# A change to a kernel

A Trainium2 kernel in Tile. Each change is traced through the code before it is run; then its result is given, and at the end why.

## The inputs

From the reference program:

~~~python
D_MODEL = 1024
BATCH = 1
SEQ = 512
DEPTH = 1
HEAD_DIM = 64
MIX_WIDTH = D_MODEL
ATTN_WIDTH = MIX_WIDTH // 2
ATTN_Q_HEADS = ATTN_WIDTH // HEAD_DIM
ATTN_KV_HEADS = 2
KV_WIDTH = ATTN_KV_HEADS * HEAD_DIM
WINDOW = 128
ATTN_BLOCK = 128
RWKV_WIDTH = MIX_WIDTH // 4
RWKV_HEADS = RWKV_WIDTH // HEAD_DIM
DECAY_LORA = 64
ICLR_LORA = 64
RWKV_LN_EPS = 64e-5
GLA_VAL_WIDTH = MIX_WIDTH // 4
GLA_HEADS = 4
GLA_VAL_DIM = GLA_VAL_WIDTH // GLA_HEADS
GLA_KEY_WIDTH = GLA_VAL_WIDTH // 2
GLA_KEY_DIM = GLA_KEY_WIDTH // GLA_HEADS
GLA_GATE_LORA = 16
GLA_GATE_NORMALIZER = 16.0
GLA_CHUNK = 64
IN_SPLITS = (ATTN_WIDTH, KV_WIDTH, KV_WIDTH, ATTN_WIDTH,
             3 * RWKV_WIDTH, RWKV_WIDTH,
             GLA_KEY_WIDTH, GLA_KEY_WIDTH, GLA_VAL_WIDTH, GLA_VAL_WIDTH)
IN_WIDTH = 2 * ATTN_WIDTH + 2 * KV_WIDTH + 4 * RWKV_WIDTH + 2 * GLA_KEY_WIDTH + 2 * GLA_VAL_WIDTH
NORM_EPS = 1e-6
DEPTH_2 = 2
N_META = 16
BLOCK_Q = 128
ROPE_THETA = 10000.0
RMS_EPS = 1e-6
def setup_inputs(seed=0):
    out = dict(first_inputs(seed))
    for name, value in second_inputs(seed + 1).items():
        if name != "x":
            out[name + "_2"] = value
    return out
def setup_inputs(seed=0):
    import zlib
    import numpy as np
    out = dict(_drawn_inputs(seed))
    spreads = {}
    factors = {'attn_sinks': 4.357,
     'rwkv_mu_w': 8.0,
     'rwkv_a0': 4.001,
     'rwkv_k_k': 5.165,
     'rwkv_k_a': 2.887,
     'rwkv_ln_w': 3.394,
     'rwkv_ln_b': 4.687,
     'gla_gk_b': 3.448,
     'gla_norm_w': 3.373,
     'da_lambda_q1_2': 8.0,
     'da_subln_2': 3.265,
     'dsa_norm_2': 4.327,
     'dsa_idx_k_norm_2': 5.623,
     'ffn_norm_2': 2.877,
     'ffn_conv_b_2': 2.923}
    for name, (base, spread) in spreads.items():
        noise = np.random.default_rng([zlib.crc32(name.encode()), seed]).standard_normal(out[name].shape)
        drawn = base * np.exp(spread * noise) if base else spread * noise
        out[name] = __import__('jax').numpy.asarray(drawn.astype(out[name].dtype))
    for name, factor in factors.items():
        out[name] = (out[name] * factor).astype(out[name].dtype)
    return out
~~~

## The kernel

This version passes the check below. Parts that the changes do not touch are left out, as marked.

~~~python
import math
from contextlib import ExitStack
import numpy as np
import concourse.bass as bass
import concourse.tile as tile
from concourse import mybir
F32 = mybir.dt.float32
F32R = mybir.dt.float32r
BF16 = mybir.dt.bfloat16
AF = mybir.ActivationFunctionType
OP = mybir.AluOpType
AX = mybir.AxisListType
PSUM = bass.MemoryType.PSUM
P = 128
D = 1024
KT = 8
L = 512
NM = 16
T = L + NM
TH = T // 2
F = 2816
FT = F // P
NEG = -1.0e30
QT = [(0, 16, 16)] + [(16 + P * i, P, 16 + P * (i + 1)) for i in range(4)]
TB = [(P * i, min(P, T - P * i)) for i in range(5)]
VECS = [("ada_b", 24), ("norm_pre", 8), ("norm_post", 8), ("mu_rkv", 6), ("mu_w", 8), ("mu_a", 8),
# ... lines 27 to 29 left out
VOFF = {}
# ... lines 31 to 34 left out
NV = _o
FIRST = (2, 0, 4, 3, 1, 5)
class Kern:
    def __init__(self, tc, I, out, dbg=None):
        self.tc, self.nc, self.I, self.out, self.dbg = tc, tc.nc, I, out, dbg or {}
        self.n = 0
    def tap(self, name, t):
        if name in self.dbg:
            self.nc.sync.dma_start(self.dbg[name], t)
    def nm(self, s):
        self.n += 1
        return f"{s}_{self.n}"
    def t(self, tag, shape, dtype=F32, bufs=None, pool=None):
        pool = pool or self.tp
        kw = {"bufs": bufs} if bufs is not None else {}
        return pool.tile(list(shape), dtype, name=self.nm(tag), tag=tag, **kw)
    def vec(self, name, i, rows=slice(0, P)):
        o = VOFF[name] + i
        return self.vecs[rows, o:o + 1]
    def wraw(self):
        return self.t("wraw", [P, KT, P], pool=self.wp, bufs=self.wraw_bufs)
    def wload(self, src, m, k0=0, kt=KT, cols=P):
        w = self.wraw()
        self.nc.sync.dma_start(w[:, :kt, :cols], src[m, :, k0:k0 + kt, :cols])
        return w[:, :kt, :cols]
    def wsplit(self, w, m=P, kt=KT, eng=None, own=False):
        hi, lo = (self.r4([P, KT, P], F32R) if own else
                  self.t(n, [P, KT, P], F32R, pool=self.wp, bufs=b) for n, b in (("whi", self.whi_bufs), ("wlo", self.wlo_bufs)))
        self.nc.scalar.copy(hi[:, :kt, :m], w)
        (eng or self.nc.vector).tensor_tensor(lo[:, :kt, :m], w, hi[:, :kt, :m].bitcast(F32), op=OP.subtract)
        return hi, lo
    def mm3(self, ps, w, x, m=P, halves=((0, TH), (TH, TH)), start=True, stop=True, kt=KT, ks=None):
        nc = self.nc
        whi, wlo = w
        for k in ks or range(kt):
            xh, xl = x[k]
            for j, (a, b) in enumerate(((whi, xh), (whi, xl), (wlo, xh))):
                for h, (o, n) in enumerate(halves):
                    nc.tensor.matmul(ps[:m, h, :n], a[:, k, :m], b[:, o:o + n],
                                     start=start and k == 0 and j == 0,
                                     stop=stop and k == kt - 1 and j == 2)
    def mmtile(self):
        return self.t("mm", [P, 2, 512], pool=self.ps, bufs=2)
    def attile(self):
        return self.t("at", [P, 2, 512], pool=self.ps, bufs=2)
    def split(self, src, hi, lo):
        self.nc.scalar.copy(hi, src)
        self.nc.vector.tensor_tensor(lo, src, hi.bitcast(F32), op=OP.subtract)
    def token_sums(self, sq, tb=TB):
        ps = self.attile()
        for i, (o, n) in enumerate(tb):
            self.nc.tensor.matmul(ps[:n, 0, i:i + 1], sq[:, o:o + n], self.ones[:sq.shape[0], 0:1], start=True, stop=True)
        return ps
    def rsqrt_tok(self, ps, n, scale, eps):
        nc = self.nc
        ms = self.t("small", [P, 8], bufs=6)
        nc.gpsimd.memset(ms, 1.0)
        if self.tail:
            nc.vector.tensor_scalar(ms[:, :n - 1], ps[:, 0, :n - 1], scale, eps, op0=OP.mult, op1=OP.add)
            nc.vector.tensor_scalar(ms[:16, n - 1:n], ps[:16, 0, n - 1:n], scale, eps, op0=OP.mult, op1=OP.add)
        else:
            nc.vector.tensor_scalar(ms[:, :n], ps[:, 0, :n], scale, eps, op0=OP.mult, op1=OP.add)
        rs = self.t("small", [P, 8], bufs=6)
        nc.gpsimd.tensor_tensor(rs[:, :n], ms[:, :n], self.mhalf[:, :n], op=OP.pow)
        return rs
    def bcast_tok(self, rs, tb=TB):
        ps = self.attile()
        nc = self.nc
        for i, (o, n) in enumerate(tb):
            for h in range(2):
                a, b = max(o, h * TH), min(o + n, (h + 1) * TH)
                if a < b:
                    nc.tensor.matmul(ps[:, h, a - h * TH:b - h * TH], rs[:n, i:i + 1].to_broadcast([n, P]),
                                     self.ident[:n, a - o:b - o], start=True, stop=True)
        return ps
    def entry(self, x, name=None, off=0):
        nc = self.nc
        parts, acc = [], []
        def tile(k):
            if name:
                g = self.vec(name, off + k)
                hi, lo = self.htile(), self.htile()
                nc.scalar.activation(hi, x[k], AF.Copy, scale=g)
                nc.vector.scalar_tensor_tensor(lo, x[k], g, hi.bitcast(F32), op0=OP.mult, op1=OP.subtract)
                parts.append((hi, lo))
            if not acc:
                acc.append(self.t("acc", [P, T], bufs=1, pool=self.sp))
                nc.scalar.activation(acc[0], x[k], AF.Square)
            else:
                sq = self.tmp()
                nc.scalar.activation(sq, x[k], AF.Square)
                nc.vector.tensor_tensor(acc[0], acc[0], sq, op=OP.add)
        def finish():
            ps = self.rsqrt_sums(acc[0], 1.0 / D, 1e-6)
            rsb = self.t("rsb", [P, T], bufs=1, pool=self.sp)
            nc.scalar.copy(self.v2(rsb), ps[:, :, :TH])
            return parts, rsb
        return tile, finish
    def htile(self):
        return self.t("h", [P, T], F32R, bufs=16)
    def rsqrt_sums(self, sq, scale, eps):
        self.tail = True
        return self.bcast_tok(self.rsqrt_tok(self.token_sums(sq), 5, scale, eps))
    @staticmethod
    def v2(ap):
        return ap.rearrange("p (a b) -> p a b", a=2)
    def r2(self, n=L):
        return self.t("r2", [P, 516], bufs=self.r2_bufs, pool=self.bp)[:, :n]
    def r4(self, shape, dtype=F32):
        return self.t("r4", shape, dtype, bufs=self.r4_bufs, pool=self.bp)
    def b2(self, n=L):
        return self.t("b2", [P, L], bufs=self.b2_bufs, pool=self.bp)[:, :n]
    def s2(self, n=L):
        return self.t("s2", [P, L], bufs=self.s2_bufs, pool=self.bp)[:, :n]
    def pj(self):
        return self.t("pj", [P, L], bufs=2, pool=self.ps)
    def rp(self):
        return self.t("rp", [P, L], bufs=3, pool=self.ps)
    def gb(self):
        return self.t("gb", [P, L], bufs=1, pool=self.ps)
    def sb(self):
        return self.t("sb", [P, L], bufs=2, pool=self.ps)
    def proj1(self, m):
        ps = self.pj()
        self.mm3(ps[:, None, :], self.wsplit(self.wload(self.I["w_in"], m)), self.h1, halves=((0, L),))
        return ps
    def rsqrt1(self, sq, scale, eps, n, psum, guard=False):
        nc = self.nc
        sq = sq if isinstance(sq, list) else [sq]
        rhs = self.ones[:, 0:1] if n == 1 else self.blk2
        ps = psum()[:, :4 * n].rearrange("p (a b) -> p a b", b=n)
        for i in range(4):
            for j, t in enumerate(sq):
                nc.tensor.matmul(ps[:, i], t[:, i * P:(i + 1) * P], rhs, start=j == 0, stop=j == len(sq) - 1)
        r = self.t("sm1", [P, 4, 2], bufs=4, pool=self.bp)[:, :, :n]
        if guard:
            nc.vector.tensor_scalar(r, ps, eps, None, op0=OP.max)
        else:
            nc.vector.tensor_scalar(r, ps, scale, eps, op0=OP.mult, op1=OP.add)
        nc.gpsimd.tensor_tensor(r, r, self.mhalf[:, :4 * n].rearrange("p (a b) -> p a b", b=n), op=OP.pow)
        ps = psum()
        m = P // n
        for j in range(n):
            for i in range(4):
                nc.tensor.matmul(ps[j * m:(j + 1) * m, i * P:(i + 1) * P],
                                 r[:, i, j:j + 1].to_broadcast([P, m]), self.ident, start=True, stop=True)
        return ps
    def gate2(self, m):
        ps = self.proj1(m)
        g = self.t("gt", [P, L], bufs=4, pool=self.bp)
        self.nc.scalar.activation(g, ps, AF.Tanh, scale=0.5)
        self.nc.vector.scalar_tensor_tensor(g, g, 1.0, ps, op0=OP.add, op1=OP.mult)
        return g
    def ada(self, m, cact):
        w = self.wraw().rearrange("p a b -> p (a b)")
        self.nc.sync.dma_start(w, self.I["ada_wT"][m])
        col = self.t("ada", [P, 1], bufs=2, pool=self.bp)
        self.nc.vector.scalar_tensor_tensor(w, w, 1.0, cact, op0=OP.mult, op1=OP.mult, accum_out=col)
        return col
    def prepare(self, x):
        nc, I = self.nc, self.I
        V = nc.vector
        sc = lambda n, w: self.t(n, [P, w], bufs=1, pool=self.bp)
        cact, th = self.r4([P, D]), self.r4([P, D])
        nc.scalar.dma_start(cact, I["c"].to_broadcast([P, D]))
        nc.scalar.activation(th, cact, AF.Tanh, scale=0.5)
        V.scalar_tensor_tensor(cact, th, 1.0, cact, op0=OP.add, op1=OP.mult)
        V.tensor_scalar(cact, cact, 0.5, None, op0=OP.mult)
        xs = [t[:, NM:] for t in x]
        acc = self.b2()
        for k in range(KT):
            sq = self.b2() if k else acc
            nc.scalar.activation(sq, xs[k], AF.Square)
            if k:
                V.tensor_tensor(acc, acc, sq, op=OP.add)
        scale, shift, self.gate = sc("scale", 8), sc("shift", 8), sc("gate", 8)
        b1 = sc("b1", 8)
        V.tensor_scalar(b1, self.vecs[:, VOFF["ada_b"] + 8:VOFF["ada_b"] + 16], 1.0, None, op0=OP.add)
        self.h1, self.first = [], []
        rsb = self.b2()
        nc.scalar.copy(rsb, self.rsqrt1(acc, 1.0 / D, 1e-6, 1, self.sb))
        for k in range(KT + 1):
            if k < KT:
                s, b = scale[:, k:k + 1], shift[:, k:k + 1]
                V.tensor_scalar(s, self.ada(8 + k, cact), b1[:, k:k + 1], self.vec("norm_pre", k), op0=OP.add,
                                op1=OP.mult)
                V.tensor_scalar(b, self.ada(k, cact), self.vec("ada_b", k), None, op0=OP.add)
                (nc.gpsimd if k % 2 else V).tensor_tensor(xs[k], xs[k], rsb, op=OP.mult)
                nc.scalar.activation(xs[k], xs[k], AF.Identity, scale=s, bias=b)
            if k < 6:
                w = self.wload(I["w_in"], FIRST[k])
                self.first.append(self.wsplit(w, own=k < 4, eng=nc.gpsimd if k < 4 else V))
            if k:
                hi, lo = self.htile(), self.htile()
                self.split(xs[k - 1], hi[:, :L], lo[:, :L])
                self.h1.append((hi, lo))
        self.cact = cact
    def gates(self):
        for k in range(KT):
            self.nc.vector.tensor_scalar(self.gate[:, k:k + 1], self.ada(16 + k, self.cact), self.vec("ada_b", 16 + k),
                                         self.vec("norm_post", k), op0=OP.add, op1=OP.mult)
    def rwkv(self, out):
        nc, I = self.nc, self.I
        A, V = nc.scalar.activation, nc.vector
        c0 = math.exp(-0.5)
        col = lambda n, w: self.t(n, [P, w], bufs=1, pool=self.bp)
        half = col("half", 4)
        V.tensor_scalar(half[:, 0:2], self.vecs[:, VOFF["w0"]:VOFF["w0"] + 2], 0.5, None, op0=OP.mult)
        V.tensor_scalar(half[:, 2:4], self.vecs[:, VOFF["a0"]:VOFF["a0"] + 2], 0.5, None, op0=OP.mult)
# ... lines 244 to 246 left out
        pss = [self.rp(), self.rp(), self.rp(), self.pj(), self.pj(), self.sb()]
        for k in range(KT):
            for ps, w in zip(pss, self.first):
                self.mm3(ps[:, None, :], w, self.h1, halves=((0, L),), ks=(k,))
        for m, ps in zip(FIRST, pss):
            zt = self.r2(1 + L)
            nc.gpsimd.memset(zt[:, 0:1], 0.0)
            nc.scalar.copy(zt[:, 1:], ps)
            if m < 4:
                d = self.r2()
            else:
                d = self.t("vz", [P, 64 + L], bufs=2, pool=self.bp)
                nc.gpsimd.memset(d[:, :64], 0.0)
                d = d[:, 64:]
            V.tensor_tensor(d, zt[:, 0:L], zt[:, 1:], op=OP.subtract)
            V.scalar_tensor_tensor(d, d, self.vec("mu_rkv", m), zt[:, 1:], op0=OP.mult, op1=OP.add)
            z[m] = d
        raw = self.wload(I["lora"], 0)
        mu = self.wraw()
        for j, n in enumerate(("mu_w", "mu_a")):
            m = self.vecs[:, VOFF[n]:VOFF[n] + 8]
            V.tensor_tensor(mu[:, :, 64 * j:64 * j + 64], raw[:, :, 64 * j:64 * j + 64],
                            m[:, :, None].to_broadcast([P, KT, 64]), op=OP.mult)
        V.tensor_tensor(raw, raw, mu, op=OP.subtract)
        pl = [self.pj(), self.pj()]
        for ps, w in zip(pl, (raw, mu)):
            self.mm3(ps[:, None, :], self.wsplit(w), self.h1, halves=((0, L),))
        lora = self.r2()
        nc.scalar.copy(lora, pl[0])
        V.tensor_tensor(lora[:, 1:], lora[:, 1:], pl[1][:, :L - 1], op=OP.add)
        A(lora[:64], lora[:64], AF.Tanh)
        wl = self.r2(3 * P)
        nc.scalar.dma_start(wl[:64, :2 * P], I["w2"])
        nc.scalar.dma_start(wl[64:, :2 * P], I["a2"])
        self.gk2 = wl[:16, 2 * P:]
        nc.scalar.dma_start(self.gk2, I["gk2"])
        gate = [self.gate2(m) for m in (6, 7)]
        self.gates()
        yield
        bonus, AR, BK, G = [], [], [], []
        GM = {}
        for hp in range(2):
            r, k, v = z[hp], z[2 + hp], z[4 + hp]
            pz = [self.rp(), self.rp()]
            for j in range(2):
                s = slice(64 * j, 64 * j + 64)
                nc.tensor.matmul(pz[j], wl[s, hp * P:(hp + 1) * P], lora[s], start=True, stop=True)
            sg, a = self.r2(), self.r2()
            A(sg, pz[0], AF.Tanh, scale=0.5, bias=half[:, hp:hp + 1])
            A(a, pz[1], AF.Tanh, scale=0.5, bias=half[:, 2 + hp:3 + hp])
            V.tensor_scalar(sg, sg, 0.5, 0.5, op0=OP.mult, op1=OP.add)
            V.tensor_scalar(a, a, 0.5, 0.5, op0=OP.mult, op1=OP.add)
            cs, cm = self.r2(), self.r2()
            V.tensor_tensor_scan(cs, self.rmask, sg, 0.0, op0=OP.mult, op1=OP.add)
            V.tensor_tensor(cm, cs, sg, op=OP.subtract)
            A(cm, cm, AF.Exp, scale=-c0)
            eL, emL = sg, self.r2()
            A(eL, cs, AF.Exp, scale=-c0)
            A(emL, cs, AF.Exp, scale=c0)
            g8 = self.t("g8", [P, 8], bufs=2, pool=self.bp)
            V.tensor_copy(g8, eL[:, 63::64])
            G.append(g8)
            sq = cs
            A(sq, k, AF.Square, scale=self.vec("k_k", hp))
            rk = self.rsqrt1(sq, None, 1e-24, 2, self.rp, guard=True)
            kk = self.r2()
            V.scalar_tensor_tensor(kk, k, self.vec("k_k", hp), rk, op0=OP.mult, op1=OP.mult)
            ar = self.t("ar", [P, 1088], bufs=2, pool=self.bp)
            nc.gpsimd.memset(ar[:, :64], 0.0)
            arv = ar[:, 64:].rearrange("p (c j t) -> p c j t", c=8, j=2)
            bk = self.r4([P, 8, 2, 64])
            w3 = lambda t: t.rearrange("p (c t) -> p c t", c=8)
            ob, ok = (0, 1) if hp == 0 else (1, 0)
            V.tensor_tensor(arv[:, :, 0], w3(kk), w3(cm), op=OP.mult)
            nc.gpsimd.tensor_tensor(kk, kk, a, op=OP.mult)
            V.tensor_tensor(bk[:, :, ob], w3(kk), w3(emL), op=OP.mult)
            V.tensor_scalar(a, a, self.vec("k_a", hp), oka[:, hp:hp + 1], op0=OP.mult, op1=OP.add)
            k2 = kk
            nc.gpsimd.tensor_tensor(k2, k, a, op=OP.mult)
            V.tensor_tensor(bk[:, :, ok], w3(k2), w3(emL), op=OP.mult)
            V.tensor_tensor(arv[:, :, 1], w3(r), w3(eL), op=OP.mult)
            V.scalar_tensor_tensor(r, r, self.vec("r_k", hp), k2, op0=OP.mult, op1=OP.mult)
            pb = self.rp()
            nc.tensor.matmul(pb, self.blk128, r, start=True, stop=True)
            V.tensor_tensor(out[hp], v, pb, op=OP.mult)
            bonus.append(out[hp])
            for q in range(2):
                for hh in range(2):
                    ps = self.rp()
                    s = slice(64 * hh, 64 * hh + 64)
                    for c in range(4):
                        cc = 4 * q + c
                        nc.tensor.matmul(ps[:, c * P:(c + 1) * P], bk[s, cc], ar[s, 64 + cc * P:64 + cc * P + P],
                                         start=True, stop=True)
                    if q == 0:
                        GM[hp, hh] = self.r4([P, 8, P])
                    V.tensor_tensor(GM[hp, hh][:, 4 * q:4 * q + 4], ps.rearrange("p (c t) -> p c t", c=4),
                                    self.gmask[:, None, :].to_broadcast([P, 4, P]), op=OP.mult)
            V.tensor_tensor(bk.rearrange("p c j t -> p c (j t)"), bk.rearrange("p c j t -> p c (j t)"),
                            g8[:, :, None].to_broadcast([P, 8, P]), op=OP.mult)
            AR.append(ar)
            BK.append(bk)
            yield
        md = self.dp.tile([4, 64, 8, 64], F32, name="md", tag="md")
        Db = self.r2().rearrange("p (i s t) -> p i s t", i=2, s=16)
        for j, (hp, hh) in enumerate(GM):
            nc.sync.dma_start(md[j], GM[hp, hh][64 * hp:64 * hp + 64, :, 0:64])
        for j in range(4):
            src = md[j]
            for b in range(4):
                ap = bass.AP(tensor=src.tensor, offset=src.offset + 16 * b * 513, ap=[[64, 8], [512, 16], [1, 16]])
                nc.sync.dma_start(Db[32 * j + 8 * b:32 * j + 8 * b + 8, 0], ap)
        xd = self.r2().rearrange("p (i s t) -> p i s t", i=2, s=16)
        X16, tmp = xd[:, 0], Db[:, 1]
        nc.sync.dma_start(X16, I["i16"].rearrange("p (s t) -> p s t", s=16))
        for j in range(15, 0, -1):
            n = 16 - j
            V.tensor_tensor(tmp[:, :j, :n], Db[:, 0, :j, j:j + 1].to_broadcast([P, j, n]),
                            X16[:, j:j + 1, j:].to_broadcast([P, j, n]), op=OP.mult)
            V.tensor_tensor(X16[:, :j, j:], X16[:, :j, j:], tmp[:, :j, :n], op=OP.subtract)
        V.tensor_copy(xd[:, 1], X16.rearrange("p s t -> p t s"))
        xdd = self.dp.tile([P, 2, 16, 16], F32, name="xdd", tag="xdd")
# ... lines 369 to 372 left out
        X, XT = half8(), half8()
        for i, ts in enumerate((X, XT)):
            for hh in range(2):
                nc.gpsimd.memset(ts[hh], 0.0)
                for hp in range(2):
                    for b in range(4):
# ... lines 379 to 386 left out
        for hp in range(2):
            uv = self.r4([P, 8, 2, 64])
            vz = bass.AP(tensor=z[4 + hp].tensor, offset=z[4 + hp].offset - 64, ap=[list(z[4 + hp].ap[0]), [1, 64 + L]])
            for q in range(2):
                f = four()
                for c in range(4):
                    o = 64 * (4 * q + c)
                    if hp == 0:
                        nc.tensor.transpose(f[:, c], vz[:, o:o + P], self.ident)
                    else:
                        nc.tensor.transpose(f[:64, c], vz[:, o + 64:o + P], self.ident)
                nc.scalar.copy(uv[kap[hp], 4 * q:4 * q + 4].rearrange("p c h t -> p c (h t)"), f[kap[hp]])
            UV.append(uv)
        at = self.r4([P, 8, P])
        for hp in range(2):
            for q in range(2):
                f = four()
                for c in range(4):
                    o = 64 + (4 * q + c) * P
                    if hp == 0:
                        nc.tensor.transpose(f[:64, c], AR[hp][:, o:o + 64], self.ident)
                    else:
                        nc.tensor.transpose(f[:, c], AR[hp][:, o - 64:o + 64], self.ident)
                nc.scalar.copy(at[hps[hp], 4 * q:4 * q + 4], f[hps[hp]])
        for hp in range(2):
            bt = self.r4([P, 8, P])
            for q in range(2):
                f = four()
# ... lines 415 to 419 left out
        def small(f, hh):
            v = eight()
            for c in range(8):
                for hp in range(2):
                    lhsT, rhs = f(hp, c)
                    nc.tensor.matmul(v[hps[hp], c], lhsT, rhs, start=True, stop=True)
            return v
# ... lines 427 to 434 left out
        for hh in range(2):
            ps = small(lambda hp, c: (X[hh][hps[hp], c], Yt[hh][hps[hp], c]), hh)
            ps2 = small(lambda hp, c: (Yt[hh][hps[hp], c], X[hh][hps[hp], c]), hh)
            V.tensor_tensor(XT[hh], XT[hh], ps, op=OP.subtract)
            V.tensor_tensor(X[hh], X[hh], ps2, op=OP.subtract)
        Y2 = half8()
        lo, hi = [slice(64 * hp, 64 * hp + 32) for hp in range(2)], [slice(64 * hp + 32, 64 * hp + 64) for hp in range(2)]
# ... lines 442 to 469 left out
        S = self.r4([P, 8, 2, 64])
# ... lines 471 to 517 left out
    def gla(self, out):
        nc, I = self.nc, self.I
        A, V = nc.scalar.activation, nc.vector
        ps = self.pj()
# ... lines 522 to 525 left out
        A(q, self.proj1(8), AF.Copy, scale=32 ** -0.5)
# ... lines 527 to 531 left out
        A(az, pz, AF.Abs, bias=b)
        V.tensor_scalar(mz, pz, b, 0.0, op0=OP.add, op1=OP.min)
        A(az, az, AF.Exp, scale=-1.0)
        A(az, az, AF.Ln, bias=1.0)
        V.tensor_tensor(az, az, mz, op=OP.subtract)
        nb = mz
        V.tensor_tensor_scan(nb, self.rmask, az, 0.0, op0=OP.mult, op1=OP.add)
        eg, eb = self.b2(), self.b2()
        i16 = 1.0 / 16
        A(eg, az, AF.Exp, scale=-i16)
        A(eb, nb, AF.Exp, scale=-i16)
# ... lines 543 to 546 left out
        V.tensor_tensor(qe, q, eb, op=OP.mult)
        yield
        def tokens(t, dst):
            ps = self.gb()
            for i in range(4):
                nc.tensor.transpose(ps[:, i * P:(i + 1) * P], t[:, i * P:(i + 1) * P], self.ident)
            nc.scalar.copy(dst, ps.rearrange("p (a b) -> p a b", a=4))
        tk = self.dp.tile([4, P, 3, P], F32, name="tk", tag="tk")
        for j, t in enumerate((k, eg, q)):
            d = self.b2().rearrange("p (a b) -> p a b", a=4)
            tokens(t, d)
            nc.sync.dma_start(tk[:, :, j, :].rearrange("a p d -> p a d"), d)
        blk = []
        for j in range(3):
# ... lines 561 to 565 left out
            blk.append(t.rearrange("p (i d) -> p i d", i=16))
        V.tensor_tensor(w3(ke), w3(nb), w3(nb)[:, :, 63:64].to_broadcast([P, 8, 64]), op=OP.subtract)
        A(ke, ke, AF.Exp, scale=i16)
        V.tensor_tensor(ke, k, ke, op=OP.mult)
        lev = []
        for n in (32, 16):
            t = self.b2()
            t3, nb3 = (a.rearrange("p (c t) -> p c t", t=2 * n) for a in (t, nb))
            C = L // (2 * n)
            V.tensor_tensor(t3, nb3, nb3[:, :, n - 1:n].to_broadcast([P, C, 2 * n]), op=OP.subtract)
            A(t3[:, :, :n], t3[:, :, :n], AF.Exp, scale=i16)
            A(t3[:, :, n:], t3[:, :, n:], AF.Exp, scale=-i16)
# ... lines 578 to 585 left out
        for hp in range(2):
# ... lines 587 to 589 left out
            tokens(v, vtok[hp])
        gate = [self.gate2(12 + hp) for hp in range(2)]
        yield
        kb, gb, qb = blk
        Ab = self.b2(256)
        nc.gpsimd.memset(Ab, 0.0)
        fa, fb = (self.b2().rearrange("p (i d) -> p i d", i=16) for _ in range(2))
        cur = kb
        for d in range(16):
            if d:
                nxt = fa if d % 2 else fb
                V.tensor_tensor(nxt[:, d:], cur[:, d - 1:15], gb[:, d:], op=OP.mult)
                cur = nxt
            pr = self.b2().rearrange("p (i d) -> p i d", i=16)
            nc.gpsimd.tensor_tensor(pr[:, d:], cur[:, d:], qb[:, d:], op=OP.mult)
            V.tensor_reduce(Ab[:, d:16 * (15 - d) + 16:17], pr[:, d:], axis=AX.X, op=OP.add)
        ad = self.dp.tile([P, 256], F32, name="ad", tag="ad")
        nc.sync.dma_start(ad, Ab)
        yield
        AT = [self.b2().rearrange("p (h a t) -> p h a t", h=2, a=4) for _ in range(2)]
        for hb in range(2):
            nc.gpsimd.memset(AT[hb], 0.0)
            for hh in range(2):
                p3 = self.gb()[:, :256].rearrange("p (a t) -> p a t", a=4)
# ... lines 614 to 634 left out
        S = self.b2().rearrange("p (c t) -> p c t", c=8)
# ... lines 636 to 669 left out
    def swa(self, out):
        nc, I = self.nc, self.I
        A, V = nc.scalar.activation, nc.vector
        k = self.s2()
        nc.scalar.copy(k, self.proj1(18))
        vT = out[3]
        nc.scalar.copy(vT, self.proj1(19))
        vt = self.s2().rearrange("p (a b) -> p a b", a=4)
        ps = self.sb()
        for i in range(4):
            nc.tensor.transpose(ps[:, i * P:(i + 1) * P], vT[:, i * P:(i + 1) * P], self.ident)
        nc.scalar.copy(vt, ps.rearrange("p (a b) -> p a b", a=4))
        sink = self.t("sink", [P, 8], bufs=1, pool=self.bp)
        nc.scalar.dma_start(sink, I["sinks"].to_broadcast([P, 8]))
        def scores(j, n):
            if n == 0:
                q[j] = out[j]
                A(q[j], self.proj1(14 + j), AF.Copy, scale=0.125)
                g[j] = self.gate2(20 + j)
            k0 = max(0, n - 1) * P
            w = (n + 1) * P - k0
            p = self.s2().rearrange("p (a b) -> p a b", a=2)
            for g2 in range(2):
                ps = self.sb()
                s = slice(64 * g2, 64 * g2 + 64)
                h = j + 4 * g2
                nc.tensor.matmul(ps[:, :w], q[j][s, n * P:(n + 1) * P], k[s, k0:k0 + w], start=True, stop=True)
                V.scalar_tensor_tensor(p[:, g2, :w], self.dist[:, 256 - w:], -(2.0 ** -(h + 1.0)), ps[:, :w],
                                       op0=OP.mult, op1=OP.add)
            sm = self.t("sm8", [P, 8], bufs=4, pool=self.bp)
            V.tensor_reduce(sm[:, 0:2], p[:, :, :w], axis=AX.X, op=OP.max)
            V.tensor_tensor(sm[:, 0:2], sm[:, 0:2], sink[:, j::4], op=OP.max)
            V.tensor_tensor(sm[:, 2:4], sink[:, j::4], sm[:, 0:2], op=OP.subtract)
            V.tensor_scalar(sm[:, 0:2], sm[:, 0:2], -1.0, None, op0=OP.mult)
            A(sm[:, 2:4], sm[:, 2:4], AF.Exp)
            for g2 in range(2):
                A(p[:, g2, :w], p[:, g2, :w], AF.Exp, bias=sm[:, g2:g2 + 1], accum_out=sm[:, 4 + g2:5 + g2])
            V.tensor_tensor(sm[:, 2:4], sm[:, 2:4], sm[:, 4:6], op=OP.add)
            V.reciprocal(sm[:, 2:4], sm[:, 2:4])
            for g2 in range(2):
                V.tensor_scalar(p[:, g2, :w], p[:, g2, :w], sm[:, 2 + g2:3 + g2], None, op0=OP.mult)
            return p, k0, w
        def values(j, n, p, k0, w):
            nk = w // P
            pt = self.sb()[:, :2 * w].rearrange("p (a b) -> p a b", b=P)
# ... lines 715 to 720 left out
            for g2 in range(2):
                s = slice(64 * g2, 64 * g2 + 64)
                for b in range(nk):
                    nc.tensor.matmul(po[s, :P], vt[:, k0 // P + b, s], pT[:, g2 * nk + b], start=b == 0, stop=b == nk - 1)
            r = slice(n * P, (n + 1) * P)
            V.scalar_tensor_tensor(out[j][:, r], g[j][:, r], 0.5, po[:, :P], op0=OP.mult, op1=OP.mult)
        q, g, last = {}, {}, None
        for j in range(4):
            for n in range(4):
                now = (j, n, *scores(j, n))
                if last:
                    values(*last)
                last = now
                yield
        values(*last)
    def first_block(self, x):
        nc, I = self.nc, self.I
        ctx = ExitStack()
        self.wraw_bufs, self.whi_bufs, self.wlo_bufs = 3, 2, 2
        self.wp = ctx.enter_context(self.tc.tile_pool(name="weights1", bufs=1))
        self.r2_bufs, self.r4_bufs, self.b2_bufs, self.s2_bufs = 12, 10, 12, 7
        self.bp = ctx.enter_context(self.tc.tile_pool(name="b1", bufs=1))
        self.dp = ctx.enter_context(self.tc.tile_pool(name="scratch", bufs=1, space=bass.MemoryType.DRAM))
        self.ps = ctx.enter_context(self.tc.tile_pool(name="psum1", bufs=1, space=PSUM))
        for k in range(KT):
            nc.sync.dma_start(x[k][:, NM:], I["xT"][k * P:(k + 1) * P])
        c = lambda n, w: (lambda t: (nc.scalar.dma_start(t, I[n]), t)[1])(self.t(n, [P, w], bufs=1, pool=self.bp))
        self.prepare(x)
        self.rmask, self.blk2, self.blk128, self.dist = c("rmask", L), c("blk2", 2), c("blk128", P), c("dist", 256)
        self.gmask, self.m16 = c("gmask", P), c("m16", 64)
        if "h1" in self.dbg:
            for k in range(KT):
                nc.sync.dma_start(self.dbg["h1"][k * P:(k + 1) * P], self.h1[k][0][:, :L].bitcast(F32))
        outs = [t[:, NM:] for t in x]
        for _ in self.rwkv(outs[4:6]):
            pass
        steps = [iter(self.gla(outs[6:8])), iter(self.swa(outs[:4]))]
        for i in [0, 1, 1] * 8:
            next(steps[i], None)
# ... lines 760 to 762 left out
        parts = []
        for j, o in enumerate(outs):
            if "yc" in self.dbg:
                nc.sync.dma_start(self.dbg["yc"][j * P:(j + 1) * P], o)
# ... lines 767 to 769 left out
        y = []
        for m in range(KT):
            ps = self.pj()
            self.mm3(ps[:, None, :], self.wsplit(self.wload(I["w_out"], m)), parts, halves=((0, L),))
            t = self.r2()
            nc.scalar.copy(t, ps)
            sq = self.b2()
            nc.scalar.activation(sq, ps, AF.Square)
            if m:
                nc.vector.tensor_tensor(acc, acc, sq, op=OP.add)
            else:
                acc = sq
            y.append(t)
            nc.scalar.dma_start(x[m], I["xTm"][m * P:(m + 1) * P])
        rsb = self.rsqrt1(acc, 1.0 / D, 1e-6, 1, self.sb)
        for m in range(KT):
            nc.vector.scalar_tensor_tensor(y[m], y[m], self.gate[:, m:m + 1], rsb, op0=OP.mult, op1=OP.mult)
            nc.vector.tensor_tensor(x[m][:, NM:], x[m][:, NM:], y[m], op=OP.add)
        ctx.close()
    def rope(self, ps, out):
        nc = self.nc
        raw = self.tmp()
        rot = self.tmp()
        nc.scalar.copy(self.v2(raw), ps[:, :, :TH])
        for b in range(4):
            nc.sync.dma_start(rot[32 * b:32 * b + 32], raw[32 * (b ^ 1):32 * (b ^ 1) + 32])
        nc.vector.tensor_tensor(self.v2(out), ps[:, :, :TH], self.v2(self.cos), op=OP.mult)
        nc.vector.tensor_tensor(rot, rot, self.sin, op=OP.mult)
        nc.vector.tensor_tensor(out, out, rot, op=OP.add)
    def tmp(self):
        return self.t("tmp", [P, T], bufs=4, pool=self.sp)
    def stacked(self, t, dup):
        nc = self.nc
        raw = self.t("dup", [P, 2, T], bufs=1, pool=self.ap)
        hs = [slice(0, 64), slice(64, P)]
        for c, s in enumerate(hs):
            for o in hs:
                nc.sync.dma_start(raw[o, c], t[s])
        if dup:
            hi, lo = (self.ks() for _ in range(2))
            nc.scalar.copy(hi, raw)
            nc.vector.tensor_tensor(lo, raw, hi.bitcast(F32), op=OP.subtract)
            return hi, lo
        hi = self.t("qs", [P, 2, T], F32R, bufs=2, pool=self.ap)
        nc.scalar.activation(hi, raw, AF.Copy, scale=0.125)
        for c, s in enumerate(hs):
            o = hs[1 - c]
            nc.vector.scalar_tensor_tensor(hi[o, c], raw[o, c], 0.125, hi[o, c].bitcast(F32), op0=OP.mult,
                                           op1=OP.subtract)
        return hi
    def ks(self):
        return self.t("ks", [P, 2, T], F32R, bufs=4, pool=self.ap)
    def rope_tables(self, rsb):
        nc = self.nc
        nc.vector.tensor_tensor(self.cos, self.cos, rsb, op=OP.mult)
        nc.vector.tensor_tensor(self.sin, self.sin, rsb, op=OP.mult)
    def head_proj(self, W, h, hx, rsb, o, eng=None):
        raws = [self.wload(W, 8 * j + h) for j in range(3)]
        res = [o, self.t("tk", [P, T], bufs=self.ahead, pool=self.ap), self.t("tv", [P, T], bufs=self.ahead, pool=self.ap)]
        for j in range(3):
            ps = self.mmtile()
            self.mm3(ps, self.wsplit(raws[j], eng=eng), hx)
            if j < 2:
                self.rope(ps, res[j])
            else:
                self.nc.vector.tensor_tensor(self.v2(res[j]), ps[:, :, :TH], self.v2(rsb), op=OP.mult)
        return res
    def v_tokens(self, vT):
        nc = self.nc
        ps = self.attile()
        f = ps.rearrange("p a b -> p (a b)")
        for j, (o, n) in enumerate(TB):
            nc.tensor.transpose(f[:n, j * P:(j + 1) * P], vT[:, o:o + n], self.ident)
        vt = self.t("vtok", [P, 5, P], bufs=2, pool=self.ap)
        nc.scalar.copy(vt[:, 0:4], f[:, 0:512].rearrange("p (a b) -> p a b", b=P))
        nc.scalar.copy(vt[:16, 4], f[:16, 512:640])
        return vt
    def scores(self, q, k, i, bias):
        nc = self.nc
        o, r, nk = QT[i]
        pieces = [(0, nk)] if nk <= 512 else [(0, TH), (TH, TH)]
        one = self.attile() if nk <= 512 else None
        res = []
        for c in range(2):
            ps = one or self.attile()
            for h, (k0, n) in enumerate(pieces):
                b = bias(i, k0, n)
                y = ps[:r, c if one else h]
                w = max(n, 256)
                for j in range(2):
                    nc.tensor.matmul(y[:, :w], q[:, c, o:o + r], k[j][:, c, k0:k0 + w], start=j == 0,
                                     stop=j == 1 and b is None)
                if b:
                    nc.tensor.matmul(y[:, b[0]:n], b[1], b[2], start=False, stop=True)
            if not one:
                res.append((ps[:r, :, :TH], (c,)))
        return res or [(one[:r, :, :nk], (0, 1))]
    def ptile(self, i):
        return self.t(f"p{i}", [P, 2, QT[i][2]], bufs=2, pool=self.ap)
    def softmax(self, q, k, i, bias):
        nc = self.nc
        o, r, nk = QT[i]
        p = self.ptile(i)
        m = self.t("small", [P, 8], bufs=6)
        sm = self.t("small", [P, 8], bufs=6)
        for ps, cs in self.scores(q, k, i, bias):
            if len(cs) == 2:
                nc.vector.tensor_reduce(m[:r, 0:2], ps, axis=AX.X, op=OP.max, negate=True)
                for c in cs:
                    nc.scalar.activation(p[:r, c, :nk], ps[:, c], AF.Exp, bias=m[:r, c:c + 1],
                                         accum_out=sm[:r, c:c + 1])
            else:
# ... lines 882 to 887 left out
    def transposed(self, ptiles):
        nc = self.nc
        aT = self.t("aT", [P, 1280], bufs=2, pool=self.ap)
        last = self.t("aTl", [16, 5, 16], bufs=2, pool=self.ap)
# ... lines 892 to 920 left out
        return main, last
    def pv(self, ps, vt, aT, cols, rows):
        nc = self.nc
        main, last = aT
# ... lines 925 to 941 left out
    def tables(self):
        self.cos = self.t("cos", [P, T], bufs=1, pool=self.ap)
        self.sin = self.t("sin", [P, T], bufs=1, pool=self.ap)
        self.nc.scalar.dma_start(self.cos, self.I["cos"])
        self.nc.scalar.dma_start(self.sin, self.I["sin"])
    def diff_attention(self, x, finish, tile):
        nc, I = self.nc, self.I
        ctx = ExitStack()
        self.ap = ctx.enter_context(self.tc.tile_pool(name="da", bufs=1))
# ... lines 951 to 966 left out
        self.rope_tables(rsb)
        def bias(i, k0, n):
            o, r, nk = QT[i]
            a, d = max(nk - r, k0), nk - r
            if a >= k0 + n:
                return None
            return a - k0, self.identb[:r, :r], self.tri[:r, a - d:k0 + n - d]
        def subln(o, sq):
            pr = self.rsqrt_sums(sq, 1.0 / P, 1e-6)
            nc.vector.tensor_tensor(self.v2(o), self.v2(o), pr[:, :, :TH], op=OP.mult)
        O = [self.t(f"o{h}", [P, T], bufs=1, pool=self.ap) for h in range(8)]
        proj, st, sqs = {}, {}, {}
        def project(h):
            if h < 8:
                proj[h] = self.head_proj(I["da_w_qkv"], h, hx, rsb, O[h])
        def stack(h):
            if h < 8:
                st[h] = self.stacked(proj[h][0], False), self.stacked(proj[h][1], True)
# ... lines 985 to 1025 left out
    def dsa_attention(self, x, finish, tile):
        nc, I = self.nc, self.I
        ctx = ExitStack()
        self.ap = ctx.enter_context(self.tc.tile_pool(name="dsa", bufs=1))
# ... lines 1030 to 1033 left out
        W = I["dsa_w_in"]
        ps = self.mmtile()
        self.mm3(ps, self.wsplit(self.wload(W, 28, cols=72), m=72), hx, m=72)
# ... lines 1037 to 1040 left out
        sq = self.tmp()
# ... lines 1042 to 1054 left out
        ps = self.attile()
# ... lines 1056 to 1083 left out
        O = [self.t(f"o{h}", [P, T], bufs=1, pool=self.ap) for h in range(8)]
        proj, st = {}, {}
        def project(h, eng=None):
            if h < 8:
                proj[h] = self.head_proj(W, h, hx, rsb, O[h], eng)
        def stack(h):
            if h < 8:
                st[h] = self.stacked(proj[h][0], False), self.stacked(proj[h][1], True)
# ... lines 1092 to 1095 left out
        for i in range(1, 5):
# ... lines 1097 to 1110 left out
            keep[i] = kb
        def bias(i, k0, n):
            if i == 0:
                return 0, self.identb[:16, :16], self.tri[:16, :16]
            return 0, self.identb, keep[i][:, k0:k0 + n]
# ... lines 1116 to 1134 left out
    def conv_ffn(self, x, finish, tile, layer):
        nc, I = self.nc, self.I
        ctx = ExitStack()
        fp = ctx.enter_context(self.tc.tile_pool(name=f"ffn{layer}", bufs=1))
# ... lines 1139 to 1141 left out
        W = I["ffn_w_up"][layer]
# ... lines 1143 to 1168 left out
        KS = [(0, 8), (8, 8), (16, 6)]
# ... lines 1170 to 1177 left out
    def second_block(self, x):
        pool = self.tc.tile_pool
        with pool(name="weights2", bufs=1) as self.wp, pool(name="second", bufs=1) as self.sp, \
                pool(name="psum2", bufs=2, space=PSUM) as self.ps:
            self.layers(x)
# ... lines 1183 to 1207 left out
    def tapx(self, name, x):
        if name in self.dbg:
            for k in range(KT):
                self.nc.sync.dma_start(self.dbg[name][k * P:(k + 1) * P], x[k])
    def setup(self, ctx):
        tc, nc, I = self.tc, self.nc, self.I
        self.cp = ctx.enter_context(tc.tile_pool(name="const", bufs=1))
        self.tp = ctx.enter_context(tc.tile_pool(name="work", bufs=6))
        c = lambda n, s, d=F32: self.cp.tile(list(s), d, name=n, tag=n)
# ... lines 1217 to 1224 left out
def pack(inputs):
# ... lines 1226 to 1236 left out
    A = {"vecs": np.concatenate([col(v[n]) for n, _ in VECS], axis=1)}
# ... lines 1238 to 1244 left out
    def tiles(w):
        k, m = w.shape
        w = np.concatenate([w, np.zeros((k, -m % P), np.float32)], axis=1)
        return w.reshape(k // P, P, -1, P).transpose(2, 1, 0, 3)
# ... lines 1249 to 1258 left out
    A["w_in"] = tiles(w[:, order])
# ... lines 1260 to 1270 left out
    A["rmask"] = np.tile((np.arange(L) % 64 != 0).astype(np.float32), (P, 1))
# ... lines 1272 to 1274 left out
    A["gmask"] = np.tile(np.concatenate([s < t, s <= t], axis=1), (2, 1)).astype(np.float32)
    A["m16"] = np.tile(((s // 16) % 2 == 1) & (t // 16 == s // 16 - 1), (2, 1)).astype(np.float32)
    A["i16"] = np.tile(np.eye(16, dtype=np.float32).reshape(1, 256), (P, 1))
# ... lines 1278 to 1280 left out
def body(tc, I, out):
    k = Kern(tc, I, out)
    with ExitStack() as ctx:
        k.setup(ctx)
        xp = ctx.enter_context(tc.tile_pool(name="x", bufs=1))
        x = [xp.tile([P, T], F32, name=f"x{j}", tag=f"x{j}") for j in range(KT)]
        k.first_block(x)
        k.second_block(x)
def kernel(**inputs):
    import concourse.bacc as bacc
    from concourse.bass_utils import run_bass_kernel_spmd
    A = pack(inputs)
    nc = bacc.Bacc("TRN2", target_bir_lowering=False, num_devices=1)
    I = {n: nc.dram_tensor(f"in_{n}_dram", a.shape, mybir.dt.from_np(a.dtype), kind="ExternalInput").ap()
         for n, a in A.items()}
    out = nc.dram_tensor("out_0_dram", (D, L), F32, kind="ExternalOutput").ap()
    with tile.TileContext(nc) as tc:
        body(tc, I, out)
    r = run_bass_kernel_spmd(nc, [{f"in_{n}_dram": a for n, a in A.items()}], core_ids=[0])
    return np.ascontiguousarray(r.results[0]["out_0_dram"].T)[None]
~~~

## The check

Each version is built for the chip and then run in the instruction-level simulator with its race detector on. The run must end, and the outputs must be finite and agree with the reference within bounds. A version can fail by a data race, a semaphore race, a deadlock, NaN or inf, wrong values, a read of memory that it has not written, or a refusal by the build. The simulator fills memory that was never written with NaN and refuses most reads of bytes that still belong to an earlier tile. Tile gives a tile its slot at its first write; tiles of one tag take their slots in the order in which the code first writes them, while other ready work may be reordered; a deadlock over slots is found when the kernel is built. The race detector takes semaphore waits and drains, with what follows from them, as order. Queue order serves between TensorE's matmuls and transposes, except in the row-tile case below; on another engine it does not order a compute instruction's write after an earlier compute instruction's read, whatever the distance. It also counts as data races, when nothing orders them, two engines on one PSUM bank and 32-partition quadrant, reads included; two matmuls from different row tiles of one tiling mode into one bank and quadrant; and two Pool instructions in which different Q7 cores both read or both write the same 16 partitions, the cores being counted from each operand's start partition. A wait on an engine's compute instruction covers its earlier compute instructions. Most reads of SBUF or PSUM bytes last written under another tensor's name are refused, padding included.

## Change 1, to the kernel above

~~~diff
--- before.py
+++ after.py
@@ -53,8 +53,8 @@
         return self.vecs[rows, o:o + 1]
     def wraw(self):
         return self.t("wraw", [P, KT, P], pool=self.wp, bufs=self.wraw_bufs)
-    def wload(self, src, m, k0=0, kt=KT, cols=P):
-        w = self.wraw()
+    def wload(self, src, m, k0=0, kt=KT, cols=P, to=None):
+        w = to if to is not None else self.wraw()
         self.nc.sync.dma_start(w[:, :kt, :cols], src[m, :, k0:k0 + kt, :cols])
         return w[:, :kt, :cols]
     def wsplit(self, w, m=P, kt=KT, eng=None, own=False):
@@ -146,6 +146,8 @@
         return self.t("b2", [P, L], bufs=self.b2_bufs, pool=self.bp)[:, :n]
     def s2(self, n=L):
         return self.t("s2", [P, L], bufs=self.s2_bufs, pool=self.bp)[:, :n]
+    def ar(self):
+        return self.t("ar", [P, 1088], bufs=2, pool=self.bp)
     def pj(self):
         return self.t("pj", [P, L], bufs=2, pool=self.ps)
     def rp(self):
@@ -163,14 +165,15 @@
         sq = sq if isinstance(sq, list) else [sq]
         rhs = self.ones[:, 0:1] if n == 1 else self.blk2
         ps = psum()[:, :4 * n].rearrange("p (a b) -> p a b", b=n)
-        for i in range(4):
-            for j, t in enumerate(sq):
-                nc.tensor.matmul(ps[:, i], t[:, i * P:(i + 1) * P], rhs, start=j == 0, stop=j == len(sq) - 1)
+        last = len(sq) - 1
+        for j, t in enumerate(sq):
+            for i in range(4):
+                nc.tensor.matmul(ps[:, i], t[:, i * P:(i + 1) * P], rhs, start=j == i == 0, stop=j == last and i == 3)
         r = self.t("sm1", [P, 4, 2], bufs=4, pool=self.bp)[:, :, :n]
         if guard:
             nc.vector.tensor_scalar(r, ps, eps, None, op0=OP.max)
         else:
-            nc.vector.tensor_scalar(r, ps, scale, eps, op0=OP.mult, op1=OP.add)
+            nc.scalar.activation(r, ps, AF.Copy, scale=scale, bias=eps)
         nc.gpsimd.tensor_tensor(r, r, self.mhalf[:, :4 * n].rearrange("p (a b) -> p a b", b=n), op=OP.pow)
         ps = psum()
         m = P // n
@@ -179,9 +182,9 @@
                 nc.tensor.matmul(ps[j * m:(j + 1) * m, i * P:(i + 1) * P],
                                  r[:, i, j:j + 1].to_broadcast([P, m]), self.ident, start=True, stop=True)
         return ps
-    def gate2(self, m):
+    def gate2(self, m, tag="gt", bufs=4):
         ps = self.proj1(m)
-        g = self.t("gt", [P, L], bufs=4, pool=self.bp)
+        g = self.t(tag, [P, L], bufs=bufs, pool=self.bp)
         self.nc.scalar.activation(g, ps, AF.Tanh, scale=0.5)
         self.nc.vector.scalar_tensor_tensor(g, g, 1.0, ps, op0=OP.add, op1=OP.mult)
         return g
@@ -195,7 +198,7 @@
         nc, I = self.nc, self.I
         V = nc.vector
         sc = lambda n, w: self.t(n, [P, w], bufs=1, pool=self.bp)
-        cact, th = self.r4([P, D]), self.r4([P, D])
+        cact, th = self.r4([P, D]), self.ar()[:, :D]
         nc.scalar.dma_start(cact, I["c"].to_broadcast([P, D]))
         nc.scalar.activation(th, cact, AF.Tanh, scale=0.5)
         V.scalar_tensor_tensor(cact, th, 1.0, cact, op0=OP.add, op1=OP.mult)
@@ -222,7 +225,8 @@
                 (nc.gpsimd if k % 2 else V).tensor_tensor(xs[k], xs[k], rsb, op=OP.mult)
                 nc.scalar.activation(xs[k], xs[k], AF.Identity, scale=s, bias=b)
             if k < 6:
-                w = self.wload(I["w_in"], FIRST[k])
+                to = self.ar()[:, :D].rearrange("p (a b) -> p a b", a=KT) if k < 4 else None
+                w = self.wload(I["w_in"], FIRST[k], to=to)
                 self.first.append(self.wsplit(w, own=k < 4, eng=nc.gpsimd if k < 4 else V))
             if k:
                 hi, lo = self.htile(), self.htile()
@@ -265,12 +269,12 @@
         mu = self.wraw()
         for j, n in enumerate(("mu_w", "mu_a")):
             m = self.vecs[:, VOFF[n]:VOFF[n] + 8]
-            V.tensor_tensor(mu[:, :, 64 * j:64 * j + 64], raw[:, :, 64 * j:64 * j + 64],
+            nc.gpsimd.tensor_tensor(mu[:, :, 64 * j:64 * j + 64], raw[:, :, 64 * j:64 * j + 64],
                             m[:, :, None].to_broadcast([P, KT, 64]), op=OP.mult)
-        V.tensor_tensor(raw, raw, mu, op=OP.subtract)
+        nc.gpsimd.tensor_tensor(raw, raw, mu, op=OP.subtract)
         pl = [self.pj(), self.pj()]
         for ps, w in zip(pl, (raw, mu)):
-            self.mm3(ps[:, None, :], self.wsplit(w), self.h1, halves=((0, L),))
+            self.mm3(ps[:, None, :], self.wsplit(w, eng=nc.gpsimd), self.h1, halves=((0, L),))
         lora = self.r2()
         nc.scalar.copy(lora, pl[0])
         V.tensor_tensor(lora[:, 1:], lora[:, 1:], pl[1][:, :L - 1], op=OP.add)
@@ -311,7 +315,7 @@
             rk = self.rsqrt1(sq, None, 1e-24, 2, self.rp, guard=True)
             kk = self.r2()
             V.scalar_tensor_tensor(kk, k, self.vec("k_k", hp), rk, op0=OP.mult, op1=OP.mult)
-            ar = self.t("ar", [P, 1088], bufs=2, pool=self.bp)
+            ar = self.ar()
             nc.gpsimd.memset(ar[:, :64], 0.0)
             arv = ar[:, 64:].rearrange("p (c j t) -> p c j t", c=8, j=2)
             bk = self.r4([P, 8, 2, 64])
@@ -685,7 +689,7 @@
             if n == 0:
                 q[j] = out[j]
                 A(q[j], self.proj1(14 + j), AF.Copy, scale=0.125)
-                g[j] = self.gate2(20 + j)
+                g[j] = self.gate2(20 + j, "gs", 2)
             k0 = max(0, n - 1) * P
             w = (n + 1) * P - k0
             p = self.s2().rearrange("p (a b) -> p a b", a=2)
@@ -738,7 +742,7 @@
         ctx = ExitStack()
         self.wraw_bufs, self.whi_bufs, self.wlo_bufs = 3, 2, 2
         self.wp = ctx.enter_context(self.tc.tile_pool(name="weights1", bufs=1))
-        self.r2_bufs, self.r4_bufs, self.b2_bufs, self.s2_bufs = 12, 10, 12, 7
+        self.r2_bufs, self.r4_bufs, self.b2_bufs, self.s2_bufs = 10, 10, 12, 7
         self.bp = ctx.enter_context(self.tc.tile_pool(name="b1", bufs=1))
         self.dp = ctx.enter_context(self.tc.tile_pool(name="scratch", bufs=1, space=bass.MemoryType.DRAM))
         self.ps = ctx.enter_context(self.tc.tile_pool(name="psum1", bufs=1, space=PSUM))
~~~

### Trace

1. The hunks in order.
 - `wload` gains `to`, a target buffer used in place of a "wraw" tile.
 - `ar()` is a helper for tag "ar": [P, 1088], bufs 2, pool bp.
 - `rsqrt1` swaps its loops, sets `start` only on the first matmul and `stop` only on the last. The unguarded evacuation moves to a ScalarE Copy with scale and bias.
 - `gate2` takes a tag and bufs.
 - `prepare`: `th` moves from "r4" to "ar", and the first four weight loads move from "wraw" to "ar".
 - `rwkv`: the `mu` products, the subtraction from `raw` and the low halves of the split move from VectorE to Pool.
 - `rwkv`: `ar = self.ar()`, same tag and shape as before.
 - `swa`: gates go to tag "gs", bufs 2.
 - `first_block`: `r2_bufs` goes from 12 to 10.

2. `wload` with `to`. `self.ar()[:, :D].rearrange("p (a b) -> p a b", a=KT)` is [128, 8, 128], and the DMA writes all 1024 columns. `wsplit` reads exactly those columns through ScalarE `copy` and Pool `tensor_tensor`. Every byte read is written under the same tile name. Closed.

3. "ar" slots. First writes run `th`, loads k = 0, 1, 2, 3, then the `ar` of hp 0 and hp 1.
 - `th` is last read by `V.scalar_tensor_tensor(cact, th, 1.0, cact, ...)`, before any load is needed.
 - Load k=2 waits for `th` or load 0 to be released. Load 0 ends with its split, whose destinations are "r4" tiles.
 - The "r4" tag holds `cact` and eight own halves, 9 of 10 slots, so each split can run.
 - Both "ar" slots are free before rwkv's first `ar`. The two live `ar` tiles are kept in `AR` and fill two slots. No cycle arises here.

4. `rsqrt1` accumulation. Does dropping `start` on columns 1..3 add stale data?
 - For n=1, `ps[:, i]` is one fp32 column and the output covers 128 partitions.
 - By the Trainium skill's PSUM page, a `first_mm` matmul clears the bits of the whole 2 KiB bank over the quadrants written. That is all four quadrants here.
 - Trip j=0, i=0 clears the bank and writes column 0. Trip i=1 finds its bit clear and overwrites. Trip i=3 does the same.
 - With a list, trips j=1 add to bits already set. With one entry, `last` is 0 and the stop falls at i=3.
 - The tile is a whole bank, so no other group lives in it. The values match the old ones.

5. The Copy activation. `r` is an SBUF fp32 tile and `ps` is PSUM, both reachable by ScalarE. An ACTIVATE computes func(scale·in + bias), and the printed unguarded calls pass float constants. The guarded call, with `scale` None, still takes the VectorE branch. The Trainium skill says immediates are accepted, and nothing printed objects to a Copy bias.

6. Pool work on `raw` and `mu`. All operands are SBUF and start at partition 0. Each Q7 core touches only its own 16 partitions from one instruction to the next, so no pair crosses cores. `mu` is written in two 64-column halves covering all 128 columns before `raw - mu` reads it. Legal and ordered.

7. "gs" with 2 slots. `g[2]` is first written in `scores(2, 0)`. `g[0]` is last read in `values(0, 3)`, issued just after `scores(1, 0)`. Only two gates are alive at a time. Meanwhile "gt" serves two rwkv gates and two gla gates in four slots. No shortage.

8. Space. Two "r2" tiles of 516·4 = 2064 bytes go away, 4128 bytes. Two "gs" tiles of 2048 bytes arrive, 4096 bytes. The sum falls by 32 bytes, so the total does not grow.

9. "r2" with 10 slots: which tiles are alive when `rwkv` enters hp = 0?
 - The projection loop makes `zt = self.r2(1 + L)` for six m, each dead after the `d` update. For m < 4 it also makes `d = self.r2()`, stored as `z[m]`. m = 4 and 5 use "vz". So z0, z1, z2, z3 remain: 4 slots.
 - `lora = self.r2()` is read by `lora[s]` in both hp trips: 5.
 - `wl = self.r2(3 * P)` is read in both trips and, through `self.gk2`, is held further: 6.
 - In trip hp=0, `sg, a = self.r2(), self.r2()`: 8. `cs, cm = self.r2(), self.r2()`: 10. All ten slots are now held.
 - `eL, emL = sg, self.r2()`: `A(emL, cs, AF.Exp, scale=c0)` is the first write of an eleventh tile.

10. Can any of the ten be released before that write?
 - z0 (`r`) is read up to the `pb` matmul, after `k2`. z2 (`k`) is read by `k2 = k * a`. Both follow `kk`.
 - z1 and z3 are read in hp=1.
 - `sg`, now `eL`, is read in `V.tensor_tensor(arv[:, :, 1], w3(r), w3(eL), ...)`. This could run ahead of the products, but the `r` it reads is not the obstacle; that question needs its own step.
 - `a` is read by `nc.gpsimd.tensor_tensor(kk, kk, a, ...)`, which needs `kk`.
 - `cm` is read by `w3(kk), w3(cm)`, which needs `kk`. `kk = self.r2()` is first written after `emL` within the tag.
 - `cs` is read by the `emL` write itself, so it cannot be released first.
 - `lora` and `wl` need the hp=1 `pz` matmuls. Their "rp" tiles come after hp=0's `pb` and score tiles in tag order, and `pb` needs `k2`, held in `kk`.

11. The remaining exit is `sg`. Could the `arv[:, :, 1]` product be hoisted above `emL` to free it? Its operands are `r` and `eL`, both ready then, and `g8` reads `eL` too. However, it is a VectorE instruction written after `V.scalar_tensor_tensor(kk, ...)`, `arv[:, :, 0]` and `bk` products, which wait on `emL`. A scheduler that reorders ready work could issue it early in principle, and then `emL` would take `sg`'s slot.
 - Following that: `kk` then needs a slot, and `cs` is released after the `rsqrt1` matmuls read it as `sq`, so `kk` would fit.
 - The escape thus hinges on hoisting that one product. The `ar` slot is free, as step 3 found. The statement that other ready work may be reordered leaves this open, so the cycle is not absolute in hp = 0.

12. In hp=1 under that escape, the dead tiles are z0, z2 and all hp=0 temporaries. Alive are z1, z3, `wl`, plus five temporaries at `emL`: 8 of 10. That trip fits. The tight point is hp=0 alone, with 11 tiles wanted in code order against 10 slots.

13. Weighing. Steps 2 to 8 found nothing wrong. In code order the `emL` write waits for a slot whose only early release would require a later VectorE product to be hoisted past blocked ones. If the waiting write holds the code's order, the build finds a deadlock. If ready work passes it, the kernel goes through with unchanged values. The eleven-in-ten count is the riskiest place, and a slot deadlock at build is the likelier forecast.

Verdict before the run: it deadlocks (chance of passing: 42 in 100).

### Result

The version passed the check.

## Why change 1 passed

A near version was refused by the build:

~~~text
ValueError: Not enough space for pool "b1" with 132.28125 kb per partition, max_allocated=0 in MemoryType.SB. There was 128.625 kb per partition left
  Pool allocated at kernel.py:746
  line 1302, in kernel: body(tc, I, out)
  line 1287, in body: with ExitStack() as ctx:
~~~

From that version to this one:

~~~diff
--- before.py
+++ after.py
@@ -743,5 +743,5 @@
         self.wraw_bufs, self.whi_bufs, self.wlo_bufs = 3, 2, 2
         self.wp = ctx.enter_context(self.tc.tile_pool(name="weights1", bufs=1))
-        self.r2_bufs, self.r4_bufs, self.b2_bufs, self.s2_bufs = 12, 10, 12, 7
+        self.r2_bufs, self.r4_bufs, self.b2_bufs, self.s2_bufs = 10, 10, 12, 7
         self.bp = ctx.enter_context(self.tc.tile_pool(name="b1", bufs=1))
         self.dp = ctx.enter_context(self.tc.tile_pool(name="scratch", bufs=1, space=bass.MemoryType.DRAM))
~~~

The tightest place is "r2" with 10 slots in the first trip of `for hp in range(2)`. In code order z0 to z3, `lora`, `wl`, `sg`, `a`, `cs` and `cm` hold all ten when `A(emL, cs, AF.Exp, scale=c0)` makes its first write.

One slot can still come free. `eL` is `sg` under another name, and its last readers are `V.tensor_copy(g8, eL[:, 63::64])` and `V.tensor_tensor(arv[:, :, 1], w3(r), w3(eL), op=OP.mult)`. Neither needs `emL` or `kk`; the second needs only `r`, `eL` and an "ar" tile. The given rule keeps first writes in order within a tag and lets other ready work move, so the product can go first and free the slot. `cs` is then free for `kk` once the `rsqrt1` matmuls have read it. That schedule is inferred; the build only shows that some order exists.

The near version differs only in keeping twelve "r2" slots. The message gives 132.28125 KiB wanted and 128.625 left, 3.65625 too many. A slot of 516·4 = 2064 bytes is padded to a multiple of 32 bytes, 2080, so two slots are 4.0625 KiB and ten give 128.21875 KiB, which fits. The two "gs" tiles add 4 KiB; without them, twelve slots come to 128.28125 KiB, which is why the kernel before the change fitted. The space rule comes from the message.

On a chip. No chip run of this version is shown, and a pass in the simulator leaves that open.

The trace in hindsight. Step 13 went wrong. Step 11 had already found that the `arv[:, :, 1]` product has both operands ready and a free "ar" slot, yet step 13 called a slot deadlock "the likelier forecast" because the product stands after blocked VectorE instructions. That assumed code order binds an engine's instructions while the build schedules them. The check states otherwise: first writes of one tag keep order, and other ready work may be reordered. "Eleven wanted in code order" is therefore not a cycle; a cycle needs every holder to depend on the waiting write, and `sg` does not.

Step 3 has a slip. `th` and load k=0 fill both "ar" slots, so load k=1 is the first to wait, not k=2. It waits for `th`, which `cact` releases, so the conclusion stands.

Step 8 leaves out the padding of a slot to a multiple of 32 bytes: two "r2" slots free 4160 bytes, not 4128, so with 4096 added the pool falls by 64 bytes, not 32, to 128.21875 KiB. Its conclusion that the total does not grow stands. The step did not tie the lower count to the space limit. No second fault was named.

To carry over. When a change lowers a tag's `bufs` below the tiles alive in code order, check for each holder whether its remaining readers depend on the waiting first write. If one holder's readers are all ready without it, Tile may run them first, and the count alone does not prove a deadlock.
